# A change to a kernel

A Trainium2 kernel in Tile. Each change is traced through the code before it is run; then its result is given, and at the end why.

## The inputs

From the reference program:

~~~python
D_MODEL = 1024
BATCH = 1
SEQ = 512
DEPTH = 2
GRID_W = 64
CTX_LEN = 256
NORM_EPS = 1e-6
N_MOD = 6
POOL_WINDOWS = (2, 4, 8, 16)
POOL_GROUP = 64
POOL_WIDTH = POOL_GROUP * len(POOL_WINDOWS)
N_HEADS = 8
N_KV_HEADS = 2
HEAD_DIM = 64
Q_PER_KV = N_HEADS // N_KV_HEADS
ATTN_WIDTH = N_HEADS * HEAD_DIM
KV_WIDTH = N_KV_HEADS * HEAD_DIM
Q_BLOCK = 128
ROPE_THETA = 10000.0
HG_HEADS = 4
HG_DK = 64
HG_DV = 64
HG_WIDTH = HG_HEADS * HG_DK
HG_CHUNK = 16
D_FF = ((8 * D_MODEL + 3 * 256 - 1) // (3 * 256)) * 256
IN_SIZES = (POOL_WIDTH,
            ATTN_WIDTH, KV_WIDTH, KV_WIDTH,
            HG_WIDTH, HG_WIDTH,
            HG_WIDTH, HG_WIDTH,
            HG_WIDTH,
            D_MODEL, D_MODEL, D_MODEL)
IN_WIDTH = sum(IN_SIZES)
IN_SPLITS = tuple(int(s) for s in np.cumsum(IN_SIZES)[:-1])
kernel_name = "hybrid_pool_gqa_hgrn2_dit_trunk"
_drawn_inputs = setup_inputs
def setup_inputs(seed: int = 0) -> dict:
    key = jax.random.key(seed)
    ks = jax.random.split(key, 24)
    f32 = jnp.float32
    nrm = lambda k, shape, s: jax.random.normal(k, shape, f32) * s
    return {
        'x': nrm(ks[0], (BATCH, SEQ, D_MODEL), 1.0),
        'c': nrm(ks[1], (BATCH, D_MODEL), 1.0),
        'ctx': nrm(ks[2], (BATCH, CTX_LEN, D_MODEL), 1.0),
        'c_ctx': nrm(ks[3], (D_MODEL,), 1.0),
        'w_ada': nrm(ks[4], (DEPTH, D_MODEL, N_MOD * D_MODEL), 0.5 * D_MODEL ** -0.5),
        'b_ada': nrm(ks[5], (DEPTH, N_MOD * D_MODEL), 0.01),
        'norm1_w': 1.0 + nrm(ks[6], (DEPTH, D_MODEL), 0.02),
        'w_in': nrm(ks[7], (DEPTH, D_MODEL, IN_WIDTH), D_MODEL ** -0.5),
        'pool_w': nrm(ks[8], (DEPTH, len(POOL_WINDOWS), POOL_GROUP, POOL_GROUP), POOL_GROUP ** -0.5),
        'pool_scale': 1.0 + nrm(ks[9], (DEPTH, POOL_WIDTH), 0.1),
        'q_norm_w': 1.0 + nrm(ks[10], (DEPTH, HEAD_DIM), 0.02),
        'k_norm_w': 1.0 + nrm(ks[11], (DEPTH, HEAD_DIM), 0.02),
        'hg_lb_logits': nrm(ks[12], (DEPTH, 2, HG_WIDTH), 0.5),
        'hg_norm_w': 1.0 + nrm(ks[13], (DEPTH, HG_DV), 0.02),
        'w_branch_pool': nrm(ks[14], (DEPTH, POOL_WIDTH, D_MODEL), POOL_WIDTH ** -0.5),
        'w_branch_attn': nrm(ks[15], (DEPTH, ATTN_WIDTH, D_MODEL), ATTN_WIDTH ** -0.5),
        'w_branch_hg': nrm(ks[16], (DEPTH, HG_WIDTH, D_MODEL), HG_WIDTH ** -0.5),
        'w_out': nrm(ks[17], (DEPTH, D_MODEL, D_MODEL), D_MODEL ** -0.5),
        'norm2_w': 1.0 + nrm(ks[18], (DEPTH, D_MODEL), 0.02),
        'w_ffn_in': nrm(ks[19], (DEPTH, D_MODEL, 2 * D_FF), D_MODEL ** -0.5),
        'w_ffn_out': nrm(ks[20], (DEPTH, D_FF, D_MODEL), D_FF ** -0.5),
    }
def setup_inputs(seed=0):
    import zlib
    import numpy as np
    out = dict(_drawn_inputs(seed))
    spreads = {}
    factors = {'ctx': 5.298,
     'b_ada': 3.652,
     'norm1_w': 6.532,
     'pool_scale': 2.673,
     'q_norm_w': 8.0,
     'k_norm_w': 8.0,
     'hg_norm_w': 8.0,
     'norm2_w': 6.79}
    for name, (base, spread) in spreads.items():
        noise = np.random.default_rng([zlib.crc32(name.encode()), seed]).standard_normal(out[name].shape)
        drawn = base * np.exp(spread * noise) if base else spread * noise
        out[name] = jnp.asarray(drawn.astype(out[name].dtype))
    for name, factor in factors.items():
        out[name] = (out[name] * factor).astype(out[name].dtype)
    return out
~~~

## The kernel

This version passes the check below. Parts that the changes do not touch are left out, as marked.

~~~python
from contextlib import ExitStack
import concourse.bass as bass
import concourse.tile as tile
from concourse import mybir
from concourse._compat import with_exitstack
F32 = mybir.dt.float32
F32R = mybir.dt.float32r
I32 = mybir.dt.int32
U8 = mybir.dt.uint8
AF = mybir.ActivationFunctionType
ALU = mybir.AluOpType
AX = mybir.AxisListType
PSUM = bass.MemoryType.PSUM
P = 128
SEQ = 512
CTX = 256
TOK = SEQ + CTX
D = 1024
KD = D // P
DEPTH = 2
NH = 8
NKV = 2
HD = 64
D_FF = 2816
NF = D_FF // P
FPARTS = ((0, 8), (8, 7), (15, 7))
EPS = 1e-6
# ... lines 28 to 34 stand in the diff
    ps = a.ap[0][0]
    return bass.AP(
        tensor=a.tensor,
        offset=a.offset + p0 * ps + off,
        ap=[[ps, n]] + [list(x) for x in dims],
    )
@with_exitstack
def trunk_kernel(ctx: ExitStack, tc: tile.TileContext, io):
    nc = tc.nc
    cst = ctx.enter_context(tc.tile_pool(name="cst", bufs=1))
    pg = ctx.enter_context(tc.tile_pool(name="pg", bufs=NG))
    pw = ctx.enter_context(tc.tile_pool(name="pw", bufs=1))
    pt = ctx.enter_context(tc.tile_pool(name="pt", bufs=1))
    ps = ctx.enter_context(tc.tile_pool(name="ps", bufs=1, space=PSUM))
    dr = ctx.enter_context(tc.tile_pool(name="dr", bufs=1, space=bass.MemoryType.DRAM))
# ... lines 50 to 64 stand in the diff
        return t
    xt = []
    for i in range(KD // 2):
        t = gt(f"x0_{i}")
        nc.sync.dma_start(t, io["xT"][:, 2 * i : 2 * i + 2, :])
        xt.append(t)
    cvec = const("cvec", [P, KD, 2])
    b_ada = const("b_ada", [P, DEPTH, 48])
    normw = const("normw", [P, DEPTH, 2, KD])
    ident = const("ident", [P, P])
    lbl = const("lb", [P, DEPTH, 4])
    masks = cst.tile([P, 7, P], U8, name="masks_u8")
    mstage = pg.tile([P, 7, P], F32, tag="G", name="mstage", padded_shape=[P, 12, P])
    nc.gpsimd.dma_start(mstage, io["masks"])
# ... lines 79 to 89 stand in the diff
        x = pt.tile([P, n], F32, tag="rs_x", name="rs_x", bufs=3)
        y = pt.tile([P, n], I32, tag="rs_y", name="rs_y", bufs=3)
        t = pt.tile([P, n], F32, tag="rs_t", name="rs_t", bufs=3)
        nc.vector.tensor_scalar(x, ss, scale, EPS, ALU.mult, ALU.add)
        nc.vector.tensor_scalar(y, x.bitcast(I32), 1, None, ALU.logical_shift_right)
        nc.vector.tensor_scalar(y, y, -1.0, float(0x5F3759DF), ALU.mult, ALU.add)
        yf = y.bitcast(F32)
        for _ in range(3):
            nc.vector.scalar_tensor_tensor(t, yf, -0.5, yf, ALU.mult, ALU.mult)
# ... lines 99 to 144 stand in the diff
        sc = 8 if n == 0 else 32
        nc.vector.scalar_tensor_tensor(
            amul[l][:, n, 0:nvec, :],
            ada[l][:, 0:nvec, sc : sc + 8],
            1.0,
            normw[:, l, n, :].unsqueeze(1).to_broadcast([P, nvec, KD]),
            ALU.add,
            ALU.mult,
        )
    def xsl(x, d, a, b):
        return x[d // 2][:, d % 2, a:b]
    def norm(l, n, x, groups, h):
        for gi, (a, b) in enumerate(groups):
            w = b - a
            nt = w // P
            acc = t2("nacc", w)
            for d in range(KD):
                sq = acc if d == 0 else t2("nsq", w)
                nc.scalar.activation(sq, xsl(x, d, a, b), AF.Square)
                if d:
                    nc.vector.tensor_tensor(acc, acc, sq, ALU.add)
            tp = pm("nrm_t")
            for j in range(nt):
                nc.tensor.transpose(tp[:, j * P : (j + 1) * P], acc[:, j * P : (j + 1) * P], ident)
            ss = pt.tile([P, nt], F32, tag="nss", name="nss", bufs=2)
            nc.vector.tensor_reduce(ss, tp[:, :w].rearrange("p (j k) -> p j k", k=P), AX.X, ALU.add)
            r = rsqrt(ss, nt, 1.0 / D)
            rb = pm("nrm_b")
            for j in range(nt):
                nc.tensor.matmul(
                    rb[:, j * P : (j + 1) * P],
                    r[:, j : j + 1].to_broadcast([P, P]),
                    ident,
# ... lines 178 to 184 stand in the diff
                nc.vector.tensor_tensor(t, xsl(x, d, a, b), rb[:, :w], ALU.mult)
                nc.scalar.activation(
                    t,
                    t,
                    AF.Identity,
                    bias=ada[l][:, v, sh + d : sh + d + 1],
                    scale=amul[l][:, n, v, d : d + 1],
                )
                split(h[d][:, 0, a:b], h[d][:, 1, a:b], t)
    def split(hi, lo, src):
        nc.scalar.copy(hi, src)
        nc.vector.tensor_tensor(lo, src, hi.bitcast(F32), ALU.subtract)
    def load_w(src, kc, ncol=P):
        pad = [P, 1024 // ncol, ncol]
        hp = pad[1] // 2
        hi = pw.tile([P, kc, ncol], F32R, tag="wh", name="wh", bufs=3, padded_shape=pad)
# ... lines 201 to 227 stand in the diff
        return [(t[:, 0], t[:, 1]) for t in tiles]
    lbs = cst.tile([P, 2, 4], F32, name="lbs")
    def lower_bounds():
        m = pt.tile([P, 4], F32, tag="lbm", name="lbm")
        e = pt.tile([P, 2, 4], F32, tag="lbe", name="lbe")
        s = pt.tile([P, 4], F32, tag="lbsum", name="lbsum")
        nc.vector.tensor_tensor(m, lbl[:, 0], lbl[:, 1], ALU.max)
        nc.vector.tensor_tensor(e, lbl, m.unsqueeze(1).to_broadcast([P, 2, 4]), ALU.subtract)
        nc.scalar.activation(e, e, AF.Exp)
        nc.vector.tensor_tensor(s, e[:, 0], e[:, 1], ALU.add)
# ... lines 238 to 256 stand in the diff
                nc.sync.dma_start(xs[:, 2 * i : 2 * i + 2, :], x[i][:, :, :SEQ])
        def cm(i):
            return load_w(io["w_cm"][l, i], KD)
        hv = gt("hv", [P, 6, 256])
        vhl = gt("vhl", [P, 6, NKV, P], F32R)
        kab = [gt(f"kab{i}", [P, 2, TOK], F32R) for i in range(NKV)]
        def hg_proj(j):
            qd = gt("qd")
# ... lines 265 to 296 stand in the diff
                    km = t3("km")
                    nc.scalar.copy(
                        km[:, :qtok].rearrange("p (b q i) -> p b q i", q=2, i=m),
                        view(k2, 0, P, 0, [[2 * m, qtok // (2 * m)], [TOK + m, 2], [1, m]]),
                    )
                for c0, cn in chunk_sets:
                    o = pm("lv")
                    for c in range(c0, c0 + cn):
                        for hh in range(2):
                            r = slice(64 * hh, 64 * hh + 64)
                            tok = slice(c * P, (c + 1) * P)
                            if lev:
                                lhs = km[r, tok]
# ... lines 310 to 312 left out
                            else:
                                lhs = qd[r, 1, tok]
# ... lines 315 to 317 left out
                    src = o.rearrange("p (h c t) -> p h c t", h=2, c=4)[:, :, :cn]
                    dst = at[:, :, c0 : c0 + cn]
                    if lev:
                        mk = masks[:, lev - 1].unsqueeze(1).unsqueeze(1).to_broadcast([P, 2, cn, P])
                        nc.vector.copy_predicated(dst, mk, src)
                    else:
                        nc.scalar.copy(dst, src)
                if not lev:
                    continue
# ... lines 327 to 355 stand in the diff
            us = {}
            for c0, cn in ((4, 2), (0, 4)):
                o = pm("ktp")
                for a in range(2):
# ... lines 360 to 377 left out
                for a, order in ((0, (4, 5, 0, 1, 2, 3)), (1, (5, 4, 3, 2, 1, 0))):
                    for i in range(5):
# ... lines 380 to 383 left out
                        for hh in range(2):
                            r = slice(64 * hh, 64 * hh + 64)
                            src = u_[r, oo + 64 * hh : oo + 64 * hh + 64]
                            dst = st[r, a, cnext, r]
                            if i == 0:
                                nc.vector.tensor_copy(dst, src)
# ... lines 390 to 396 stand in the diff
                w = cn * P
                o = po("hgo")
                for c in range(c0, c0 + cn):
                    oo = slice((c - c0) * P, (c - c0 + 1) * P)
# ... lines 401 to 412 left out
                    for hh in range(2):
# ... lines 414 to 416 left out
                            at[:, hh, c],
                            start=False,
                            stop=True,
# ... lines 420 to 426 stand in the diff
                    )
                sq = t2("hsq", 512)
                nc.scalar.activation(sq[:, :w], tp[:, :w], AF.Square)
                ss = pt.tile([P, 8], F32, tag="hss", name="hss", bufs=2)
                nc.vector.tensor_reduce(
                    ss[:, : 2 * cn], sq[:, :w].rearrange("p (c k) -> p c k", k=HD), AX.X, ALU.add
                )
                r = rsqrt(ss[:, : 2 * cn], 2 * cn, 1.0 / HD)
                on = t2("on", 512)
                nc.vector.tensor_tensor(
                    on[:, :w].rearrange("p (c k) -> p c k", k=HD),
                    tp[:, :w].rearrange("p (c k) -> p c k", k=HD),
# ... lines 439 to 461 stand in the diff
                hl = load_w(io["w_tm"][l, i, kp], 4, 256)
                out += [(hl[0][:, k], hl[1][:, k]) for k in range(4)]
            return out
        def tm(wts, t):
            o = pd("tm")
            for k in range(KD):
                for jj in range(3):
                    lhs = h[k][:, 1 if jj == 1 else 0, t * P : (t + 1) * P]
                    nc.tensor.matmul(
                        o[:, :256],
                        lhs,
                        wts[k][1 if jj == 2 else 0],
                        start=(k == 0 and jj == 0),
                        stop=(k == KD - 1 and jj == 2),
                    )
            return o
# ... lines 478 to 496 stand in the diff
            s = sq.rearrange("p (h a f i) -> p h a f i", h=nh, a=2, f=2)
            v5 = v.rearrange("p h (a f i) -> p h a f i", a=2, f=2)
            for f in range(2):
                sn = rsin[:, t].rearrange("p (a f i) -> p a f i", a=2, f=2)[:, :, f]
                nc.vector.tensor_tensor(
                    s[:, :, :, f], v5[:, :, :, 1 - f], sn.unsqueeze(1).to_broadcast([P, nh, 2, 16]), ALU.mult
# ... lines 503 to 506 left out
        def tm_hv():
            wts = tm_weights(0)
# ... lines 509 to 511 left out
        def tm_kv():
            wts = tm_weights(1)
            for t in (4, 5, 0, 1, 2, 3):
                o = tm(wts, t)
                vv = o[:, 128:256].rearrange("p (g k) -> p g k", g=NKV)
                nc.scalar.copy(vhl[:, t, :, 0:HD], vv)
                nc.vector.tensor_tensor(
                    vhl[:, t, :, HD:P], vv, vhl[:, t, :, 0:HD].bitcast(F32), ALU.subtract
                )
                kv = qk_norm(o[:, 0:128], NKV, t, 1)
                kh = pt.tile([P, NKV, 2, 2, HD], F32R, tag="kh", name="kh", bufs=2)
# ... lines 523 to 529 stand in the diff
                        nc.tensor.transpose(
                            tp[:, oo : oo + P],
                            kh[:, g, a].rearrange("p d k -> p (d k)").bitcast(F32),
                            ident,
                        )
                for g in range(NKV):
                    nc.scalar.copy(
                        kab[g][:, :, t * P : (t + 1) * P],
                        tp[:, g * 256 : g * 256 + 256].rearrange("p (a t) -> p a t", a=2),
                    )
        def tm_q(hq, qt):
            wts = tm_weights(2 + hq)
            for t in range(nqt):
                o = tm(wts, t)
# ... lines 544 to 550 stand in the diff
                        qh[:, hd].rearrange("p d k -> p (d k)").bitcast(F32),
                        ident,
                    )
                for i in range(2):
                    nc.scalar.copy(
                        qt[2 * hq + i][:, :, t * P : (t + 1) * P],
                        tp[:, i * 256 : (i + 1) * 256].rearrange("p (a t) -> p a t", a=2),
                    )
        def attn_pair(i, qt):
            a32 = t3("a32")
            for hh in range(2):
# ... lines 562 to 565 left out
                for t0, nt, k0, nk in units:
                    nkeys = nk * P
                    pts = [gt("ptp", [P, 2, 3, 256], F32R) for _ in range((nk + 2) // 3)]
                    for t in range(t0, t0 + nt):
                        s = pm("s")
                        lhs = qt[i][:, hh, t * P : (t + 1) * P]
                        for a in range(2):
# ... lines 573 to 576 left out
                            for oo, s0, s1 in rng:
                                nc.tensor.matmul(
                                    s[:, oo : oo + s1 - s0],
                                    lhs,
                                    kab[g][:, a, s0:s1],
                                    start=(a == 0),
                                    stop=(a == 1),
                                )
# ... lines 585 to 607 stand in the diff
                    for kt_ in range(nk):
                        for b in range(2):
                            nc.tensor.matmul(
                                o[:, :w],
                                vhl[:, k0 + kt_, g],
# ... lines 613 to 617 left out
                    dst = a32[r, t0 * P : t0 * P + w]
                    nc.scalar.copy(dst, o[64:128, :w])
                    nc.vector.tensor_tensor(dst, o[0:64, :w], dst, ALU.add)
            out = gt(f"ao{i}", dtype=F32R)
            split(out[:, 0, :qtok], out[:, 1, :qtok], a32[:, :qtok])
# ... lines 623 to 628 stand in the diff
                wd = SEQ + 16 if last else TOK + 32
                u, sa, sb = (
                    pg.tile([P, TOK + 32], F32, tag="G", name=n_, padded_shape=[P, 2 * TOK])
# ... lines 632 to 660 left out
                for (s, e), off in segs:
                    ii = slice(off + 8, off + 8 + e - s)
# ... lines 663 to 669 left out
                    for p_, c_ in ((off + 8, 1), (off + e - s, 9)):
                        nc.vector.tensor_tensor(
                            sb[:, p_ : p_ + 8], sb[:, p_ : p_ + 8], prc[:, j, c_ : c_ + 8], ALU.mult
                        )
# ... lines 674 to 680 stand in the diff
                    )
# ... lines 682 to 725 stand in the diff
        for d in range(KD):
            yt = gt(f"y{d}", dtype=F32R)
            split(yt[:, 0, :qtok], yt[:, 1, :qtok], y32[d // 2][:, d % 2, :qtok])
            y.append(yt)
        x = []
        for i in range(KD // 2):
            t = gt(f"xr_{i}")
            if l == 0:
                nc.sync.dma_start(t, io["xT"][:, 2 * i : 2 * i + 2, :])
            else:
                nc.sync.dma_start(t[:, :, :SEQ], xs[:, 2 * i : 2 * i + 2, :])
            x.append(t)
# ... lines 738 to 778 stand in the diff
    c = {}
    c["ident"] = np.eye(P, dtype=f)
    i = np.arange(P)
    m = np.zeros((P, 7, P), f)
    for lev in range(7):
# ... lines 784 to 798 left out
    for gi, w in enumerate(POOL_WINDOWS):
# ... lines 800 to 805 left out
def _layout(inp):
# ... lines 807 to 820 left out
    po, hq, zf, zb, hg, gp = 0, 8, 12, 14, 16, 18
# ... lines 822 to 839 left out
    pw = np.zeros((DEPTH, 2, P, P), np.float32)
    for gi in range(4):
# ... lines 842 to 850 left out
def kernel(**inputs):
# ... lines 852 to 856 left out
    io = {
        k: nc.dram_tensor(k + "_dram", v.shape, mybir.dt.from_np(v.dtype), kind="ExternalInput").ap()
        for k, v in arrays.items()
    }
    io["out"] = nc.dram_tensor("out_dram", (P, KD, SEQ), F32, kind="ExternalOutput").ap()
# ... lines 862 to 866 left out
~~~

## The check

Each version is built for the chip and then run in the instruction-level simulator with its race detector on. The run must end, and the outputs must be finite and agree with the reference within bounds. A version can fail by a data race, a semaphore race, a deadlock, NaN or inf, wrong values, a read of memory that it has not written, or a refusal by the build. The simulator fills memory that was never written with NaN and refuses most reads of bytes that still belong to an earlier tile. Tile gives a tile its slot at its first write; tiles of one tag take their slots in the order in which the code first writes them, while other ready work may be reordered; a deadlock over slots is found when the kernel is built.

## Change 1, to the kernel above

~~~diff
--- before.py
+++ after.py
@@ -28,7 +28,7 @@
 LAT = (0, SEQ)
 CT = (SEQ, TOK)
 N_CM = 34
-NG = 20
+NG = 22
 POOL_WINDOWS = (2, 4, 8, 16)
 def view(t, p0, n, off, dims):
     a = t[:]
@@ -50,15 +50,15 @@
     def gt(name, shape=(P, 2, TOK), dtype=F32):
         return pg.tile(list(shape), dtype, tag="G", name=name)
     def t2(name, n, dtype=F32):
-        return pt.tile([P, n], dtype, tag="t2", name=name, bufs=5, padded_shape=[P, 512])
+        return pt.tile([P, n], dtype, tag="t2", name=name, bufs=3, padded_shape=[P, 512])
     def t3(name):
         return pt.tile([P, TOK], F32, tag="t3", name=name, bufs=4)
     def pd(name):
-        return ps.tile([P, 512], F32, tag="d", name=name, bufs=3)
+        return ps.tile([P, 512], F32, tag="d", name=name, bufs=2)
     def pm(name):
         return ps.tile([P, 1024], F32, tag="m", name=name, bufs=2)
     def po(name):
-        return ps.tile([P, 512], F32, tag="o", name=name, bufs=1)
+        return ps.tile([P, 512], F32, tag="t", name=name, bufs=2)
     def const(name, shape, dtype=F32):
         t = cst.tile(list(shape), dtype, tag=name, name=name)
         nc.gpsimd.dma_start(t, io[name])
@@ -79,11 +79,9 @@
     nc.vector.tensor_copy(masks, mstage)
     rcos = const("rcos", [P, 4, HD])
     rsin = const("rsin", [P, 4, HD])
-    qkn = const("qkn", [P, DEPTH, 2, HD])
     hgn = const("hgn", [P, DEPTH])
     pscale = const("pscale", [P, DEPTH, 2])
     prc = const("prc", [P, 2, 17])
-    poolw = const("poolw", [P, DEPTH, 2, P])
     cs = cst.tile([P, KD, 2], F32, name="cs")
     nc.scalar.activation(cs, cvec, AF.Silu)
     def rsqrt(ss, n, scale):
@@ -99,46 +97,37 @@
             nc.vector.tensor_tensor(t, t, x, ALU.mult)
             nc.vector.scalar_tensor_tensor(yf, t, 1.5, yf, ALU.add, ALU.mult)
         return yf
-    def adaln(l, chunks, nvec):
-        for c in chunks:
-            for g in range(4):
-                cg = 4 * c + g
-                acc = [
-                    pt.tile([P, 256], F32, tag=f"acc{v}", name="acc", bufs=1) for v in range(nvec)
-                ]
-                for kh in range(4):
-                    w = pw.tile([P, 2, 256], F32, tag="wa", name="wa", bufs=2)
-                    nc.sync.dma_start(w, io["w_ada"][l, cg][:, kh * 512 : (kh + 1) * 512])
-                    for k in range(2):
-                        kk = 2 * kh + k
-                        for v in range(nvec):
-                            s = cs[:, kk, v : v + 1]
-                            if kk == 0:
-                                nc.vector.tensor_scalar(acc[v], w[:, k], s, None, ALU.mult)
-                            else:
-                                nc.vector.scalar_tensor_tensor(
-                                    acc[v], w[:, k], s, acc[v], ALU.mult, ALU.add
-                                )
-                tp = po("ada_t")
+    def ada_cg(l, cg, nvec):
+        acc = [pt.tile([P, 256], F32, tag=f"acc{v}", name="acc", bufs=1) for v in range(nvec)]
+        for kh in range(4):
+            w = pw.tile([P, 2, 256], F32, tag="wa", name="wa", bufs=2)
+            nc.sync.dma_start(w, io["w_ada"][l, cg][:, kh * 512 : (kh + 1) * 512])
+            for k in range(2):
+                kk = 2 * kh + k
                 for v in range(nvec):
-                    for j in range(2):
-                        b = 2 * v + j
-                        nc.tensor.transpose(
-                            tp[:, b * P : (b + 1) * P], acc[v][:, j * P : (j + 1) * P], ident
-                        )
-                nc.vector.tensor_reduce(
-                    ada[l][:, 0:nvec, 2 * cg : 2 * cg + 2],
-                    tp[:, : nvec * 256].rearrange("p (v j k) -> p v j k", v=nvec, j=2),
-                    AX.X,
-                    ALU.add,
-                )
-            sl = slice(8 * c, 8 * c + 8)
-            nc.vector.tensor_tensor(
-                ada[l][:, 0:nvec, sl],
-                ada[l][:, 0:nvec, sl],
-                b_ada[:, l, sl].unsqueeze(1).to_broadcast([P, nvec, 8]),
-                ALU.add,
-            )
+                    s = cs[:, kk, v : v + 1]
+                    if kk == 0:
+                        nc.vector.tensor_scalar(acc[v], w[:, k], s, None, ALU.mult)
+                    else:
+                        nc.vector.scalar_tensor_tensor(acc[v], w[:, k], s, acc[v], ALU.mult, ALU.add)
+        tp = po("ada_t")
+        for v in range(nvec):
+            for j in range(2):
+                b = 2 * v + j
+                nc.tensor.transpose(
+                    tp[:, b * P : (b + 1) * P], acc[v][:, j * P : (j + 1) * P], ident
+                )
+        sl = slice(2 * cg, 2 * cg + 2)
+        dst = ada[l][:, 0:nvec, sl]
+        nc.vector.tensor_reduce(
+            dst,
+            tp[:, : nvec * 256].rearrange("p (v j k) -> p v j k", v=nvec, j=2),
+            AX.X,
+            ALU.add,
+        )
+        nc.vector.tensor_tensor(
+            dst, dst, b_ada[:, l, sl].unsqueeze(1).to_broadcast([P, nvec, 2]), ALU.add
+        )
     ada = [cst.tile([P, 2, 48], F32, tag=f"ada{l}", name=f"ada{l}") for l in range(DEPTH)]
     amul = [cst.tile([P, 2, 2, KD], F32, tag=f"amul{l}", name=f"amul{l}") for l in range(DEPTH)]
     def modmul(l, n, nvec):
@@ -178,7 +167,7 @@
                     start=True,
                     stop=True,
                 )
-            v = 0 if a == 0 else 1
+            v = 1 if a >= SEQ else 0
             sh = 0 if n == 0 else 24
             for d in range(KD):
                 t = t2("nt", w)
@@ -201,27 +190,33 @@
         lo = pw.tile([P, kc, ncol], F32R, tag="wl", name="wl", bufs=3, padded_shape=pad)
         for k in range(0, kc, hp):
             n = min(hp, kc - k)
-            raw = pw.tile([P, n, ncol], F32, tag="wr", name="wr", bufs=3, padded_shape=[P, hp, ncol])
+            raw = pw.tile([P, n, ncol], F32, tag="wr", name="wr", bufs=2, padded_shape=[P, hp, ncol])
             nc.sync.dma_start(raw, src[:, k * ncol : (k + n) * ncol])
             split(hi[:, k : k + n], lo[:, k : k + n], raw)
         return hi, lo
-    def dense(wts, acts, groups, evac, pool=pd):
-        outs = [pool("dn") for _ in groups]
+    def dgroup(wts, acts, grp, evac):
+        s, e = grp
+        o = pd("dn")
         nk = len(wts)
         for i, (w, a) in enumerate(zip(wts, acts)):
             for j in range(3):
-                lhs = w[1] if j == 2 else w[0]
-                x = a[1] if j == 1 else a[0]
-                for o, (s, e) in zip(outs, groups):
-                    nc.tensor.matmul(
-                        o[:, : e - s],
-                        lhs,
-                        x[:, s:e],
-                        start=(i == 0 and j == 0),
-                        stop=(i == nk - 1 and j == 2),
-                    )
-        for o, (s, e) in zip(outs, groups):
-            evac(o[:, : e - s], s, e)
+                nc.tensor.matmul(
+                    o[:, : e - s],
+                    w[1] if j == 2 else w[0],
+                    (a[1] if j == 1 else a[0])[:, s:e],
+                    start=(i == 0 and j == 0),
+                    stop=(i == nk - 1 and j == 2),
+                )
+        evac(o[:, : e - s], s, e)
+    def dense(wts, acts, groups, evac):
+        for g in groups:
+            dgroup(wts, acts, g, evac)
+    def dense_list(jobs):
+        for early in (True, False):
+            for w, acts, groups, ev in jobs:
+                for gi, g in enumerate(groups):
+                    if early == (gi + 1 < len(groups)):
+                        dgroup(w, acts, g, ev)
     def wk(hl, n):
         return [(hl[0][:, k], hl[1][:, k]) for k in range(n)]
     def ak(tiles):
@@ -238,19 +233,50 @@
         nc.vector.reciprocal(s, s)
         nc.vector.tensor_tensor(lbs[:, 0], e[:, 1], s, ALU.mult)
         nc.vector.tensor_tensor(lbs[:, 1], e[:, 0], s, ALU.mult)
-    adaln(0, (1, 0), 2)
+    for c in (1, 0):
+        acc = pm("ada_p")
+        for g in range(4):
+            for kh in range(2):
+                w = pg.tile([P, 4, 256], F32, tag="G", name="wa0", padded_shape=[P, 6, 256])
+                nc.sync.dma_start(w, io["w_ada"][0, 4 * c + g][:, kh * 1024 : (kh + 1) * 1024])
+                for k in range(4):
+                    kk = 4 * kh + k
+                    nc.tensor.matmul(
+                        acc[0:2, g * 256 : (g + 1) * 256],
+                        cs[:, kk, :],
+                        w[:, k],
+                        start=(kk == 0),
+                        stop=(kk == KD - 1),
+                    )
+        tp = po("ada_t")
+        for hf in range(2):
+            row = t2("ada_r", 512)
+            nc.scalar.copy(row[0:2], acc[0:2, hf * 512 : (hf + 1) * 512])
+            for j in range(4):
+                nc.tensor.transpose(
+                    tp[:, (4 * hf + j) * 2 : (4 * hf + j) * 2 + 2], row[0:2, j * P : (j + 1) * P], ident[0:2, 0:2]
+                )
+        sl = slice(8 * c, 8 * c + 8)
+        nc.vector.tensor_tensor(
+            ada[0][:, :, sl],
+            tp[:, 0:16].rearrange("p (j v) -> p v j", v=2),
+            b_ada[:, 0, sl].unsqueeze(1).to_broadcast([P, 2, 8]),
+            ALU.add,
+        )
     modmul(0, 0, 2)
     lower_bounds()
     x = xt
     for l in range(DEPTH):
         last = l == DEPTH - 1
-        qgroups = [LAT] if last else [LAT, CT]
-        agroups = [LAT, CT]
+        qgroups = [LAT] if last else [CT, LAT]
+        agroups = [CT, LAT]
         qtok = SEQ if last else TOK
         nqt = qtok // P
         h = [gt(f"h{l}_{d}", dtype=F32R) for d in range(KD)]
         norm(l, 0, x, agroups, h)
         ha = ak(h)
+        qkn = cst.tile([P, 2, HD], F32, tag="qkn", name="qkn")
+        nc.gpsimd.dma_start(qkn, io["qkn"][:, l])
         if l:
             xs = dr.tile([P, KD, SEQ], F32, name="xs")
             for i in range(KD // 2):
@@ -265,32 +291,30 @@
             q2 = gt("q2")
             k2 = gt("k2")
             f2 = gt("f2")
+            jobs = []
             for dirn in range(2):
-                ai = 1 - dirn
-                ki = dirn
-                lb = lbs[:, 0, 2 * dirn + j : 2 * dirn + j + 1]
-                ol = lbs[:, 1, 2 * dirn + j : 2 * dirn + j + 1]
-                def ev(o, s, e):
-                    f = f2[:, ai, s:e]
-                    k = k2[:, ki, s:e]
+                def ev(o, s, e, dirn=dirn):
+                    lb = lbs[:, 0, 2 * dirn + j : 2 * dirn + j + 1]
+                    ol = lbs[:, 1, 2 * dirn + j : 2 * dirn + j + 1]
+                    f = f2[:, 1 - dirn, s:e]
+                    k = k2[:, dirn, s:e]
                     nc.scalar.activation(f, o, AF.Sigmoid)
                     nc.scalar.activation(k, o, AF.Sigmoid, scale=-1.0)
                     if l:
                         nc.vector.tensor_scalar(f, f, ol, lb, ALU.mult, ALU.add)
                         nc.vector.tensor_scalar(k, k, ol, None, ALU.mult)
-                dense(wk(cm(3 * j + dirn), KD), ha, agroups, ev)
+                jobs.append((wk(cm(3 * j + dirn), KD), ha, agroups, ev))
             def evq(o, s, e):
                 nc.scalar.copy(qd[:, 0, s:e], o)
                 nc.vector.tensor_tensor(q2[:, 0, s:e], f2[:, 0, s:e], qd[:, 0, s:e], ALU.mult)
                 nc.vector.tensor_tensor(q2[:, 1, s:e], f2[:, 1, s:e], qd[:, 0, s:e], ALU.mult)
                 nc.vector.tensor_tensor(qd[:, 1, s:e], k2[:, 0, s:e], k2[:, 1, s:e], ALU.add)
-            dense(wk(cm(3 * j + 2), KD), ha, qgroups, evq)
+            jobs.append((wk(cm(3 * j + 2), KD), ha, qgroups, evq))
+            dense_list(jobs)
             return qd, q2, k2, f2
         chunk_sets = [(0, 4)] if last else [(0, 4), (4, 2)]
         def hg_mix(j, qd, q2, k2, f2):
             at = gt("at", [P, 2, 6, P])
-            pp = f2
-            nb = TOK
             for lev in range(8):
                 m = 1 << (lev - 1) if lev else 0
                 if lev:
@@ -327,29 +351,17 @@
                 nb2 = TOK // (2 * m)
                 nq2 = qtok // (2 * m)
                 oq = view(q2, 0, P, 0, [[2 * m, nq2], [TOK + m, 2], [1, m]])
-                iq = view(pp, 0, P, 1, [[2, nq2], [nb - 1, 2], [0, m]])
+                iq = view(f2, 0, P, m, [[2 * m, nq2], [TOK - m, 2], [0, m]])
                 nc.vector.tensor_tensor(oq, oq, iq, ALU.mult)
-                if m == 1:
-                    for a, pa in ((0, 1), (1, 0)):
-                        ok = view(k2, 0, P, a * TOK + a, [[2, nb2]])
-                        ik = view(f2, 0, P, pa * TOK + pa, [[2, nb2]])
-                        nc.vector.tensor_tensor(ok, ok, ik, ALU.mult)
-                else:
-                    ok = view(k2, 0, P, 0, [[2 * m, nb2], [TOK + m, 2], [1, m]])
-                    ik = view(pp, 0, P, nb + 1, [[2, nb2], [nb - 1, 2], [0, m]])
+                for a, pa in ((0, 1), (1, 0)):
+                    ok = view(k2, 0, P, a * (TOK + m), [[2 * m, nb2], [1, m]])
+                    ik = view(f2, 0, P, pa * TOK + pa * m, [[2 * m, nb2], [0, m]])
                     nc.vector.tensor_tensor(ok, ok, ik, ALU.mult)
-                big = 3 * TOK // (2 if lev % 2 else 4)
-                np_ = pt.tile(
-                    [P, 3 * nb2], F32, tag=f"pp{lev % 2}", name="pp", padded_shape=[P, big]
-                ).rearrange("p (a b) -> p a b", a=3)
-                na = 2 if m == 1 else 3
-                pv = view(pp, 0, P, 0, [[nb, na], [2, nb2]])
-                pv1 = view(pp, 0, P, 1, [[nb, na], [2, nb2]])
-                nc.vector.tensor_tensor(np_[:, :na], pv, pv1, ALU.mult)
-                if m == 1:
-                    nc.scalar.copy(np_[:, 2], np_[:, 0])
-                pp = np_
-                nb = nb2
+                pv = view(f2, 0, P, 0, [[TOK, 2], [2 * m, nb2]])
+                pv1 = view(f2, 0, P, m, [[TOK, 2], [2 * m, nb2]])
+                nc.vector.tensor_tensor(pv, pv, pv1, ALU.mult)
+            pc = pt.tile([P, 2, 6], F32, tag="pc", name="pc", bufs=2)
+            nc.vector.tensor_copy(pc, view(f2, 0, P, 0, [[TOK, 2], [P, 6]]))
             kt = gt("kt", [P, 2, 6, P])
             st = gt("st", [P, 2, 6, P])
             nc.gpsimd.memset(st, 0.0)
@@ -390,7 +402,7 @@
                             else:
                                 pa = 1 if a == 0 else 0
                                 nc.vector.scalar_tensor_tensor(
-                                    dst, st[r, a, c, r], pp[r, pa, c : c + 1], src, ALU.mult, ALU.add
+                                    dst, st[r, a, c, r], pc[r, pa, c : c + 1], src, ALU.mult, ALU.add
                                 )
             res = []
             for c0, cn in chunk_sets:
@@ -420,7 +432,7 @@
                         )
                 o32 = t2("o32", 512)
                 nc.scalar.copy(o32[:, :w], o[:, :w])
-                tp = pm("hgt")
+                tp = po("hgt")
                 for c in range(cn):
                     nc.tensor.transpose(
                         tp[:, c * P : (c + 1) * P], o32[:, c * P : (c + 1) * P], ident
@@ -439,23 +451,24 @@
                     r.unsqueeze(2).to_broadcast([P, 2 * cn, HD]),
                     ALU.mult,
                 )
-                tb = pm("hgb")
+                tb = po("hgb")
                 for c in range(cn):
                     nc.tensor.transpose(tb[:, c * P : (c + 1) * P], on[:, c * P : (c + 1) * P], ident)
                 res.append((tb, c0 * P, w))
             return res
-        hgo = [gt(f"hgo{j}", dtype=F32R) for j in range(2)]
-        def hg_read(j, res):
+        hg32 = gt("hg32")
+        def hg_gate(j):
             sg = t3("sg")
             dense(
                 wk(cm(6 + j), KD), ha, qgroups,
                 lambda o, s, e: nc.scalar.activation(sg[:, s:e], o, AF.Silu),
             )
+            return sg
+        def hg_read(j, res, sg):
             for tb, s, w in res:
                 nc.vector.scalar_tensor_tensor(
-                    sg[:, s : s + w], tb[:, :w], hgn[:, l : l + 1], sg[:, s : s + w], ALU.mult, ALU.mult
-                )
-                split(hgo[j][:, 0, s : s + w], hgo[j][:, 1, s : s + w], sg[:, s : s + w])
+                    hg32[:, j, s : s + w], tb[:, :w], hgn[:, l : l + 1], sg[:, s : s + w], ALU.mult, ALU.mult
+                )
         def tm_weights(i):
             out = []
             for kp in range(2):
@@ -478,19 +491,19 @@
         def qk_norm(o, nh, t, which):
             w = nh * HD
             n = f"qk{which}"
-            sq = t2("qsq", w)
+            sq = pt.tile([P, w], F32, tag="tq", name="qsq", bufs=3, padded_shape=[P, 256])
             nc.scalar.activation(sq, o, AF.Square)
             ss = pt.tile([P, nh], F32, tag=n + "ss", name="qss", bufs=2)
             nc.vector.tensor_reduce(ss, sq.rearrange("p (h k) -> p h k", k=HD), AX.X, ALU.add)
             r = rsqrt(ss, nh, 1.0 / HD)
             if which == 0:
                 nc.vector.tensor_scalar(r, r, HD ** -0.5, None, ALU.mult)
-            v = t2("qv", w).rearrange("p (h k) -> p h k", k=HD)
+            v = pt.tile([P, w], F32, tag="tq", name="qv", bufs=3, padded_shape=[P, 256]).rearrange("p (h k) -> p h k", k=HD)
             nc.vector.tensor_tensor(
                 v, o.rearrange("p (h k) -> p h k", k=HD), r.unsqueeze(2).to_broadcast([P, nh, HD]), ALU.mult
             )
             nc.vector.tensor_tensor(
-                v, v, qkn[:, l, which].unsqueeze(1).to_broadcast([P, nh, HD]), ALU.mult
+                v, v, qkn[:, which].unsqueeze(1).to_broadcast([P, nh, HD]), ALU.mult
             )
             if t >= 4:
                 return v
@@ -523,7 +536,7 @@
                 bc = kv.unsqueeze(2).to_broadcast([P, NKV, 2, HD])
                 nc.scalar.copy(kh[:, :, 0], bc)
                 nc.vector.tensor_tensor(kh[:, :, 1], bc, kh[:, :, 0].bitcast(F32), ALU.subtract)
-                tp = pm("ktr")
+                tp = pd("ktr")
                 for g in range(NKV):
                     for a in range(2):
                         oo = (2 * g + a) * P
@@ -544,7 +557,7 @@
                 q = qk_norm(o[:, :256], NH // 2, t, 0)
                 qh = pt.tile([P, NH // 2, 2, HD], F32R, tag="kh", name="qh", bufs=2)
                 split(qh[:, :, 0], qh[:, :, 1], q)
-                tp = po("qtr")
+                tp = pd("qtr")
                 for hd in range(NH // 2):
                     nc.tensor.transpose(
                         tp[:, hd * P : (hd + 1) * P],
@@ -585,23 +598,27 @@
                         nm = pt.tile([P, 1], F32, tag="nm", name="nm", bufs=4)
                         nc.vector.tensor_reduce(nm, s[:, :nkeys], AX.X, ALU.max, negate=True)
                         e = t3("e")
-                        nc.scalar.activation(e[:, :nkeys], s[:, :nkeys], AF.Exp, bias=nm)
                         den = pt.tile([P, 1], F32, tag="den", name="den", bufs=4)
-                        nc.vector.tensor_reduce(den, e[:, :nkeys], AX.X, ALU.add)
+                        nc.scalar.activation(e[:, :nkeys], s[:, :nkeys], AF.Exp, bias=nm, accum_out=den)
                         nc.vector.reciprocal(den, den)
-                        nc.scalar.activation(e[:, :nkeys], e[:, :nkeys], AF.Copy, scale=den)
-                        tp = pm("ptr")
-                        for kt_ in range(nk):
-                            nc.tensor.transpose(
-                                tp[:, kt_ * P : (kt_ + 1) * P], e[:, kt_ * P : (kt_ + 1) * P], ident
-                            )
+                        if t % 2:
+                            nc.scalar.activation(e[:, :nkeys], e[:, :nkeys], AF.Copy, scale=den)
+                        else:
+                            nc.vector.tensor_scalar(e[:, :nkeys], e[:, :nkeys], den, None, ALU.mult)
                         qs = slice((t - t0) * P, (t - t0 + 1) * P)
                         for b, k1 in enumerate(range(0, nk, 3)):
                             kn = min(3, nk - k1)
+                            tp = po("ptr")
+                            for kt_ in range(kn):
+                                nc.tensor.transpose(
+                                    tp[:, kt_ * P : (kt_ + 1) * P],
+                                    e[:, (k1 + kt_) * P : (k1 + kt_ + 1) * P],
+                                    ident,
+                                )
                             split(
                                 pts[b][:, 0, :kn, qs],
                                 pts[b][:, 1, :kn, qs],
-                                tp[:, k1 * P : (k1 + kn) * P].rearrange("p (k q) -> p k q", q=P),
+                                tp[:, : kn * P].rearrange("p (k q) -> p k q", q=P),
                             )
                     o = po("pv")
                     w = nt * P
@@ -623,6 +640,8 @@
             return out
         def pool_branch():
             outs = []
+            poolw = t2("poolw", 2 * P).rearrange("p (a b) -> p a b", a=2)
+            nc.sync.dma_start(poolw, io["poolw"][:, l])
             for j in range(2):
                 out = gt(f"po{j}", dtype=F32R)
                 segs = [(LAT, 0)] if last else [(LAT, 0), (CT, SEQ + 16)]
@@ -674,7 +693,7 @@
                     nc.vector.tensor_tensor(sb[:, ii], sb[:, ii], u[:, ii], ALU.subtract)
                     o = po("pool")
                     nc.tensor.matmul(
-                        o[:, : e - s], poolw[:, l, j], sb[:, ii], start=True, stop=True
+                        o[:, : e - s], poolw[:, j], sb[:, ii], start=True, stop=True
                     )
                     nc.scalar.activation(
                         sa[:, ii], o[:, : e - s], AF.Copy, scale=pscale[:, l, j : j + 1]
@@ -682,44 +701,56 @@
                     split(out[:, 0, s:e], out[:, 1, s:e], sa[:, ii])
                 outs.append(out)
             return outs
-        pr = [hg_proj(0)]
+        def gate(d, b, raw):
+            sg = pt.tile([P, TOK], F32, tag="gate", name="gate", bufs=3)
+            f = AF.Identity if raw else AF.Sigmoid
+            dense(
+                wk(cm(10 + 3 * d + b), KD), ha, qgroups,
+                lambda o, s, e: nc.scalar.activation(sg[:, s:e], o, f),
+            )
+            return sg
+        pr0 = hg_proj(0)
         tm_hv()
-        r0 = hg_mix(0, *pr[0])
-        hg_read(0, r0)
-        p1 = hg_proj(1)
-        r1 = hg_mix(1, *p1)
-        hg_read(1, r1)
+        mark = tc.cur_priority
         tm_kv()
-        qt = []
-        ao = []
+        pr1 = hg_proj(1)
+        with tc.high_priority(tc.cur_priority - mark + 500):
+            r0 = hg_mix(0, *pr0)
+        mark = tc.cur_priority
+        qt = [gt(f"qt{i}", [P, 2, TOK], F32R) for i in range(4)]
         for hq in range(2):
-            qt += [gt(f"qt{i}", [P, 2, TOK], F32R) for i in range(2)]
             tm_q(hq, qt)
-            ao += [attn_pair(2 * hq + i, qt) for i in range(2)]
+        sgs = [hg_gate(j) for j in range(2)]
+        with tc.high_priority(tc.cur_priority - mark + 500):
+            hg_read(0, r0, sgs[0])
+            r1 = hg_mix(1, *pr1)
+            hg_read(1, r1, sgs[1])
+        ao = [attn_pair(i, qt) for i in range(4)]
+        early = [gate(0, b, True) for b in range(3)]
         pouts = pool_branch()
-        adaln(l, (2, 3, 4, 5), 1 if last else 2)
-        modmul(l, 1, 1 if last else 2)
+        hgo = [gt(f"hgo{j}", dtype=F32R) for j in range(2)]
+        for j in range(2):
+            split(hgo[j][:, 0, :qtok], hgo[j][:, 1, :qtok], hg32[:, j, :qtok])
         bacts = [ak(pouts), ak(ao), ak(hgo)]
         y = []
         y32 = []
         for d in range(KD):
-            gates = []
-            for b in range(3):
-                sg = pt.tile([P, TOK], F32, tag="gate", name="gate", bufs=3)
-                dense(
-                    wk(cm(10 + 3 * d + b), KD), ha, qgroups,
-                    lambda o, s, e: nc.scalar.copy(sg[:, s:e], o),
-                )
-                gates.append(sg)
+            gates = [gate(d, b, False) for b in range(3)] if d else early
             wb = wk(load_w(io["w_br"][l, d], KD), KD)
             for b, (k0, kn) in enumerate(((0, 2), (2, 4), (6, 2))):
                 sg = gates[b]
-                nc.scalar.activation(sg[:, :qtok], sg[:, :qtok], AF.Sigmoid)
+                if d == 0:
+                    nc.scalar.activation(sg[:, :qtok], sg[:, :qtok], AF.Sigmoid)
                 def ev(o, s, e):
                     nc.vector.tensor_tensor(sg[:, s:e], o, sg[:, s:e], ALU.mult)
                 dense(wb[k0 : k0 + kn], bacts[b], qgroups, ev)
             if d % 2 == 0:
                 y32.append(gt("y32"))
+            if l == 0:
+                for cg in range(8 + d * 12 // KD, 8 + (d + 1) * 12 // KD):
+                    ada_cg(0, cg, 2)
+                if d == KD - 1:
+                    modmul(0, 1, 2)
             yd = y32[d // 2][:, d % 2, :qtok]
             nc.vector.tensor_tensor(yd, gates[0][:, :qtok], gates[1][:, :qtok], ALU.add)
             nc.vector.tensor_tensor(yd, yd, gates[2][:, :qtok], ALU.add)
@@ -738,41 +769,74 @@
         ya = ak(y)
         def resid(x, d, gcol):
             def ev(o, s, e):
-                v = 0 if s == 0 else 1
+                v = 1 if s >= SEQ else 0
                 xx = xsl(x, d, s, e)
                 nc.vector.scalar_tensor_tensor(
                     xx, o, ada[l][:, v, gcol + d : gcol + d + 1], xx, ALU.mult, ALU.add
                 )
             return ev
-        for d in range(KD):
-            dense(wk(load_w(io["w_o"][l, d], KD), KD), ya, qgroups, resid(x, d, 16))
+        two = [(0, 256), (256, SEQ)] if last else [CT, LAT]
+        def dense_seq(jobs, split_tail):
+            n = len(jobs) - (3 if split_tail else 0)
+            for ld, acts, ev in jobs[:n]:
+                dense(ld(), acts, qgroups, ev)
+            dense_list([(ld(), acts, two, ev) for ld, acts, ev in jobs[n:]])
+        dense_seq(
+            [
+                (lambda d=d: wk(load_w(io["w_o"][l, d], KD), KD), ya, resid(x, d, 16))
+                for d in range(KD)
+            ],
+            True,
+        )
         h2 = [gt(f"h2{l}_{d}", dtype=F32R) for d in range(KD)]
-        norm(l, 1, x, qgroups, h2)
+        norm(l, 1, x, two, h2)
         h2a = ak(h2)
+        todo = []
         if not last:
-            adaln(l + 1, (1, 0), 2)
-            modmul(l + 1, 0, 2)
+            todo = [(0, cg, 2) for cg in range(20, 24)] + [
+                (1, cg, 2 if cg < 8 else 1) for cg in range(24)
+            ]
         for f0, fn in FPARTS:
             g = []
+            jobs = []
             for i in range(f0, f0 + fn):
                 sa = pt.tile([P, TOK], F32, tag="gate", name="sa", bufs=3)
-                dense(
-                    wk(load_w(io["w_f1"][l, 2 * i], KD), KD), h2a, qgroups,
-                    lambda o, s, e: nc.scalar.activation(sa[:, s:e], o, AF.Silu),
-                )
                 gg = gt("g", dtype=F32R)
-                def ev(o, s, e):
+                def eva(o, s, e, sa=sa):
+                    nc.scalar.activation(sa[:, s:e], o, AF.Silu)
+                def evb(o, s, e, sa=sa, gg=gg):
                     nc.vector.tensor_tensor(sa[:, s:e], o, sa[:, s:e], ALU.mult)
                     split(gg[:, 0, s:e], gg[:, 1, s:e], sa[:, s:e])
-                dense(wk(load_w(io["w_f1"][l, 2 * i + 1], KD), KD), h2a, qgroups, ev)
+                jobs.append((2 * i, eva))
+                jobs.append((2 * i + 1, evb))
                 g.append(gg)
+            ldf = lambda i: wk(load_w(io["w_f1"][l, i], KD), KD)
+            n0 = 3 if f0 == 0 else 0
+            dense_list([(ldf(i), h2a, two, ev) for i, ev in jobs[:n0]])
+            for n, (i, ev) in enumerate(jobs[n0:]):
+                dense(ldf(i), h2a, qgroups, ev)
+                if n % 3 != 2 and todo:
+                    ada_cg(*todo.pop(0))
             ga = ak(g)
-            for d in range(KD):
-                w = wk(load_w(io["w_f2"][l, f0 * KD * P * P + d * fn * P * P :][: fn * P * P].rearrange("(p c) -> p c", p=P), fn), fn)
-                dense(w, ga, qgroups, resid(x, d, 40))
-                if last and f0 + fn == NF:
-                    nc.sync.dma_start(io["out"][:, d], xsl(x, d, 0, SEQ))
-_SHAPES = {}
+            def ldo(d):
+                src = io["w_f2"][l, f0 * KD * P * P + d * fn * P * P :][: fn * P * P]
+                return wk(load_w(src.rearrange("(p c) -> p c", p=P), fn), fn)
+            def evo(d):
+                r = resid(x, d, 40)
+                def ev(o, s, e):
+                    r(o, s, e)
+                    if last and f0 + fn == NF:
+                        nc.sync.dma_start(io["out"][:, d, s:e], xsl(x, d, s, e))
+                return ev
+            dense_seq(
+                [(lambda d=d: ldo(d), ga, evo(d)) for d in range(KD)],
+                f0 + fn == NF and not last,
+            )
+        for t in todo:
+            ada_cg(*t)
+        if not last:
+            modmul(1, 0, 2)
+            modmul(1, 1, 1)
 def _consts():
     import numpy as np
     f = np.float32
~~~

### Trace

1. Inventory, in the diff's order.
- `NG` 20 to 22, tag "G". Tag "t2" 5 to 3 slots, PSUM "d" 3 to 2, PSUM "o" becomes "t" with 2.
- Constants `qkn` and `poolw` go; `qkn` returns per layer in `cst`, `poolw` in a "t2" slot.
- `adaln` becomes `ada_cg`, one column group per call. `norm` picks `v` by `a >= SEQ`.
- "wr" 3 to 2; `dense` goes group by group; `dense_list` is new.
- The first ada chunks run on TensorE through "G" and "m" tiles.
- Group order becomes CT, LAT.
- `hg_mix` multiplies decays in place in `f2`; tags "pp0" and "pp1" go, "pc" comes.
- "hgt", "hgb" and "ptr" move to "t"; "ktr" and "qtr" to "d". New tag "tq".
- `hg32` replaces early `hgo`; the call order changes under `high_priority`. Softmax uses `accum_out`. The FFN, gates and residuals are re-sequenced.

2. PSUM space. "d" is 2 banks, "m" is 2 slots of 4 KiB, so 4 banks, and "t" is 2 banks: 8 of 8, as many as 3+4+1 before.

3. SBUF bytes per partition. Added: two G slots of 6144 = 12288; "tq" 3*1024 = 3072; "pc" 2*48, padded to 64 or 128 each, so 128 to 256. Removed: "t2" 2*2048 = 4096; "pp1" 1152*4 = 4608; "pp0" 576*4 = 2304; "wr" 2048; `qkn` 512; `poolw` 2048. That is +15488 to +15616 against -15616. No growth, so the build still has room.

4. Does the TensorE ada path give the same numbers? `w_ada[0, 4*c+g]` holds 8 rows of 256; `kh*1024` takes four, and `kk = 4*kh + k` runs 0..7. Output `acc[0:2, g*256:...]` puts two groups in each bank. With g=1, `start=(kk == 0)` clears the bits of that bank, but g=0 has finished at kk=7, and the Trainium skill (PSUM page) says only bits are cleared, not data. `row[0:2]` takes 512 columns; transposes fill `tp` columns 0..15 for hf 0,1 and j 0..3. Index 4*hf+j is chunk 8c+4hf+j, and "p (j v) -> p v j" matches `ada[0][:, :, sl]`. Only rows 0:2 of `acc` and `row` are read, and those are written. One PSUM input meets one SBUF input, which is legal.

5. Is every `ada` column written before use? Layer 0: c=1,0 gives columns 0..15 for `modmul(0,0,2)`. In the d loop, d=0 gives cg 8; d=3 gives 12,13; d=7 gives 18,19, hence columns 16..39. `resid(x,d,16)` needs 16..23, and `modmul(0,1,2)` with the shift of the second `norm` needs 24..39. Columns 40..47 are cg 20..23, the head of `todo`. Part 0 has 13 jobs after `n0`, with pops at n=0,1,3,4,..., nine in all, before its `dense_seq`. Later parts pop up to 10 each: 29 places for 28 entries. Layer 1 gets v=1 only for cg below 8; its later reads have s=0 or 256, so v=0. Nothing unwritten is read.

6. Decay levels. At level m, f2[a, b*m] must hold the product of block b. The q factor starts at m with steps 2m and TOK-m: x=0 reads plane 0 block 2b+1, x=1 reads m+TOK-m=TOK, plane 1 block 2b; the old view gave the same blocks. For k, a=0 uses TOK+m (plane 1, block 2b+1); a=1 uses plane 0, block 2b. The old third plane was a copy of plane 0, so this agrees. Then `pv` times `pv1` advances all of it: m=1 gives pairs, m=64 leaves products at 0,128,...,640. `pc` copies [TOK,2],[P,6] after lev 7, and `pc[r, pa, c:c+1]` indexes it as before. `km` is copied ahead of the k2 update.

7. `dense_list` order. With [CT, LAT], CT of all jobs comes first, then LAT; `evq` follows both f jobs in each pass. In the last layer the q job has one group, which falls in the late pass, after both f LAT groups. Default arguments bind `dirn`, `sa`, `gg`. Three jobs hold three "wh" and three "wl" slots, exactly the buffers, and no fourth load is needed to finish them.

8. Can "G" run out? At `hg_mix(0)`: h 8, hv, vhl, kab 2 =12, pr0 4, pr1 4 =20, at 21. `st` takes the 22nd slot, and `kt` follows at the latest when `f2` of j=0 is free after `pc`. At `hg_mix(1)`: 12 + q2,k2 + qt 4 + hg32 + at = 20, `st` 21, `kt` 22, provided `qd` ends with level 0. Printed uses of `qd` after its projection stop at `lhs = qd[r, 1, tok]`; the operands of the output matmul are in left-out lines, so this remains the tight spot. Attention: h 8, vhl, kab 2, qt 4, hg32 = 16, plus two `ptp` and outputs as qt tiles retire. Branch: h 8, ao 4, po 2, hgo 2, y32 4 = 20. FFN: x 4, h2 8, g 8 = 20. All fit.

9. Can "t" block? With two chunk sets, tb of set 0 holds one slot; hgo, hgt, hgb of set 1 pass through the other. Both tb then wait for `hg_read(0)`. Between lie `tm_q`, whose "qtr" is now "d", and `hg_gate`, also "d". Neither needs "t", so `hg_read(0)` is reached and frees both before `hg_mix(1)` opens its "hgo". `tm` and "ktr"/"qtr" need at most two "d" slots.

10. Smaller tags. "t3" has 4: two `sg` plus `km` rotating. "t2" has 3: acc, nsq/nt; or o32, hsq, on; `poolw` holds one through the pool branch, where no other printed "t2" use stands. "tq" needs two per `qk_norm`. Layer 1's `qkn` waits on layer 0's readers.

11. Softmax. `accum_out=den` sums exp over `nkeys` in fp32, replacing a reduce of the same values; the Trainium skill (ScalarE tables page) describes that accumulator along the free dimension. Transposes go up to three at a time into at most 384 columns of one bank, and `tp[:, : kn * P]` reads just those.

12. Gates: d=0 stores raw values with Identity, then applies Sigmoid; d>0 applies Sigmoid at evacuation. `hg32[:, j]` is written by both reads over qtok before its splits. Output slices cover LAT once.

13. Forecast: no fault was met. The riskiest item is the 22-slot peak in `hg_mix(1)`, closed by `nc.vector.tensor_copy(pc, ...)`, which ends `f2`, with `qd` ending at level 0. The remaining doubt is a slot deadlock there. A pass is expected.

Verdict before the run: it passes the check (chance of passing: 84 in 100).

### Result

The version passed the check.

## Why change 1 passed

A near version read memory that it had not written, or went out of bounds:

~~~text
RuntimeError: Attempt to read data for sbuf tensor amul1_109 (id: 26) accessed memory that's uninitialized
~~~

From that version to this one (the hunks that bear on the fault; 10 others are left out):

~~~diff
--- before.py
+++ after.py
@@ -711,24 +712,24 @@
         pr0 = hg_proj(0)
         tm_hv()
+        mark = tc.cur_priority
+        tm_kv()
         pr1 = hg_proj(1)
-        sgs = [hg_gate(j) for j in range(2)]
-        r0 = hg_mix(0, *pr0)
-        hg_read(0, r0, sgs[0])
-        tm_kv()
-        r1 = hg_mix(1, *pr1)
-        hg_read(1, r1, sgs[1])
+        with tc.high_priority(tc.cur_priority - mark + 500):
+            r0 = hg_mix(0, *pr0)
+        mark = tc.cur_priority
         qt = [gt(f"qt{i}", [P, 2, TOK], F32R) for i in range(4)]
         for hq in range(2):
             tm_q(hq, qt)
-        ao = []
-        for i in range(4):
-            ao.append(attn_pair(i, qt))
-            if l == 0:
-                for cg in range(8 + 3 * i, 11 + 3 * i):
-                    ada_cg(0, cg, 2)
-        if l == 0:
-            modmul(0, 1, 2)
+        sgs = [hg_gate(j) for j in range(2)]
+        with tc.high_priority(tc.cur_priority - mark + 500):
+            hg_read(0, r0, sgs[0])
+            r1 = hg_mix(1, *pr1)
+            hg_read(1, r1, sgs[1])
+        ao = [attn_pair(i, qt) for i in range(4)]
         early = [gate(0, b, True) for b in range(3)]
         pouts = pool_branch()
+        hgo = [gt(f"hgo{j}", dtype=F32R) for j in range(2)]
+        for j in range(2):
+            split(hgo[j][:, 0, :qtok], hgo[j][:, 1, :qtok], hg32[:, j, :qtok])
         bacts = [ak(pouts), ak(ao), ak(hgo)]
         y = []
@@ -746,4 +747,9 @@
             if d % 2 == 0:
                 y32.append(gt("y32"))
+            if l == 0:
+                for cg in range(8 + d * 12 // KD, 8 + (d + 1) * 12 // KD):
+                    ada_cg(0, cg, 2)
+                if d == KD - 1:
+                    modmul(0, 1, 2)
             yd = y32[d // 2][:, d % 2, :qtok]
             nc.vector.tensor_tensor(yd, gates[0][:, :qtok], gates[1][:, :qtok], ALU.add)
@@ -827,6 +833,9 @@
                 f0 + fn == NF and not last,
             )
+        for t in todo:
+            ada_cg(*t)
         if not last:
             modmul(1, 0, 2)
+            modmul(1, 1, 1)
 def _consts():
     import numpy as np
~~~

The riskiest point is layer 1's second modulation. The kernel before the change ran `modmul(l, 1, 1 if last else 2)` in every layer. The new code calls `modmul(0, 1, 2)` only under `if l == 0:`, so layer 1's multiplier needs a call elsewhere. Here that is `modmul(1, 1, 1)` under `if not last:` at the end of layer 0, beside `modmul(1, 0, 2)`.

Without it, `norm(l, 1, x, two, h2)` in layer 1 reads `scale=amul[l][:, n, v, d : d + 1]` with l=1, n=1, and no printed line has written that half of the tile. The near version lacked the call. Its message names `amul1_109`, the tile tagged `amul1`; that the reader is this activation is likely, since the message names no instruction.

The call's reach is also sufficient. It writes v=0 only, and both groups of `two`, (0, 256) and (256, 512), give v=0. Its inputs, columns 32 to 39 of `ada[1]`, are cg 16 to 19. `todo` holds 28 entries and the FFN offers 9 + 10 + 10 = 29 pops, so the added `for t in todo:` loop finds the list empty and cannot be what mended the run.

The deciding rule is the simulator's refusal of a read of unwritten memory, stated by the check and seen in the message.

On a chip. No chip run of this version is shown, and a pass in the simulator leaves that open.

The trace in hindsight. The forecast was right. Step 5 came nearest to the near version's fault: it recounted the `ada` columns and the 29 places for 28 entries correctly. However, it closed on "Nothing unwritten is read" without naming `modmul(1, 1, 1)`, the writer of layer 1's second half of `amul`. Step 13 instead ranked the slots of `hg_mix(1)` as riskiest. Step 8 rested there on left-out lines for the life of `qd`, and the pass settles that the build finds no slot deadlock. The byte sums of step 3 and the bank sum of step 2 recount correctly.

To carry over. When a per-layer call is split into hand-placed calls for particular layers, list every layer and index that a later line reads, and name the writer of each, derived tiles such as `amul` included as well as their sources.
